# A change to a kernel

A Trainium2 kernel in Tile for eight cores. Each change is traced through the code before it is run; then its result is given, and at the end why.

## The inputs

From the reference program:

~~~python
D_MODEL = 1024
BATCH = 1
SEQ = 512
DEPTH = 1
HG_HEADS = 8
HG_DK = 128
HG_DV = 128
HG_WIDTH = HG_HEADS * HG_DK
HG_VWIDTH = HG_HEADS * HG_DV
HG_CHUNK = 64
NSA_HEADS = 16
NSA_KV = 4
NSA_GROUP = NSA_HEADS // NSA_KV
NSA_DH = 64
NSA_WIDTH = NSA_HEADS * NSA_DH
NSA_KVW = NSA_KV * NSA_DH
CMP_LEN = 32
CMP_STRIDE = 16
CMP_HIDDEN = 256
SEL_BLOCK = 64
SEL_TOPK = 16
WINDOW = 512
Q_BLOCK = 64
ROPE_THETA = 500000.0
ROPE_DIM = NSA_DH // 4
D_FF = 4 * D_MODEL
PLE_DIM = 256
EPS = 1e-6
NEG = -1e30
IN_SIZES = [HG_WIDTH, HG_WIDTH, HG_VWIDTH, HG_VWIDTH,
            NSA_WIDTH, 6 * NSA_KVW, 3 * NSA_HEADS,
            D_MODEL, D_MODEL]
N_IN = int(sum(IN_SIZES))
SPLIT_POINTS = [int(v) for v in np.cumsum(IN_SIZES)[:-1]]
kernel_name = "hybrid_hgrn2_nsa_sandwich_block"
_drawn_inputs = setup_float32
def setup_float32(seed: int = 0) -> dict:
    key = jax.random.key(0)
    k = jax.random.split(key, 24)
    f32 = jnp.float32
    nrm = lambda kk, shape, sc: jax.random.normal(kk, shape, f32) * sc
    gain = lambda kk, n: 1.0 + 0.05 * jax.random.normal(kk, (DEPTH, n), f32)
    return {
        "x": nrm(k[0], (BATCH, SEQ, D_MODEL), 1.0),
        "p": nrm(k[1], (DEPTH, BATCH, SEQ, PLE_DIM), 1.0),
        "w_in": nrm(k[2], (DEPTH, D_MODEL, N_IN), D_MODEL ** -0.5),
        "w_branch_a": nrm(k[3], (DEPTH, HG_VWIDTH, D_MODEL), HG_VWIDTH ** -0.5),
        "w_branch_b": nrm(k[4], (DEPTH, NSA_WIDTH, D_MODEL), NSA_WIDTH ** -0.5),
        "w_out": nrm(k[5], (DEPTH, D_MODEL, D_MODEL), D_MODEL ** -0.5),
        "norm_pre_mix": gain(k[6], D_MODEL),
        "norm_post_mix": gain(k[7], D_MODEL),
        "norm_pre_mlp": gain(k[8], D_MODEL),
        "norm_post_mlp": gain(k[9], D_MODEL),
        "hg_lb_logits": nrm(k[10], (DEPTH + 1, HG_WIDTH), 0.5),
        "hg_gnorm": gain(k[11], HG_DV),
        "cmp_pe_k": nrm(k[12], (DEPTH, CMP_LEN, NSA_DH), 0.1),
        "cmp_pe_v": nrm(k[13], (DEPTH, CMP_LEN, NSA_DH), 0.1),
        "cmp_wk1": nrm(k[14], (DEPTH, CMP_LEN * NSA_DH, CMP_HIDDEN), (CMP_LEN * NSA_DH) ** -0.5),
        "cmp_wk2": nrm(k[15], (DEPTH, CMP_HIDDEN, NSA_DH), CMP_HIDDEN ** -0.5),
        "cmp_wv1": nrm(k[16], (DEPTH, CMP_LEN * NSA_DH, CMP_HIDDEN), (CMP_LEN * NSA_DH) ** -0.5),
        "cmp_wv2": nrm(k[17], (DEPTH, CMP_HIDDEN, NSA_DH), CMP_HIDDEN ** -0.5),
        "w_up": nrm(k[18], (DEPTH, D_MODEL, D_FF), D_MODEL ** -0.5),
        "w_down": nrm(k[19], (DEPTH, D_FF, D_MODEL), D_FF ** -0.5),
        "w_ple": nrm(k[20], (DEPTH, PLE_DIM, D_MODEL), PLE_DIM ** -0.5),
        "w_ple_gate": nrm(k[21], (DEPTH, D_MODEL, D_MODEL), D_MODEL ** -0.5),
        "norm_ple": gain(k[22], D_MODEL),
    }
def setup_float32(seed=0):
    import zlib
    import numpy as np
    out = dict(_drawn_inputs(seed))
    spreads = {}
    factors = {'cmp_pe_k': 8.0}
    for name, (base, spread) in spreads.items():
        noise = np.random.default_rng([zlib.crc32(name.encode()), seed]).standard_normal(out[name].shape)
        drawn = base * np.exp(spread * noise) if base else spread * noise
        out[name] = jnp.asarray(drawn.astype(out[name].dtype))
    for name, factor in factors.items():
        out[name] = (out[name] * factor).astype(out[name].dtype)
    return out
def setup_inputs():
    return {k: jnp.asarray(v).astype(jnp.bfloat16) for k, v in setup_float32(0).items()}
~~~

## The kernel

This version passes the check below.

~~~python
import ml_dtypes
import numpy as np
from contextlib import ExitStack
import concourse.bass as bass
import concourse.tile as tile
from concourse import mybir
AF = mybir.ActivationFunctionType
OP = mybir.AluOpType
AX = mybir.AxisListType
BF = mybir.dt.bfloat16
F32 = mybir.dt.float32
I32 = mybir.dt.int32
U8 = mybir.dt.uint8
D = 1024
T = 512
TOK = 64
EPS = 1e-6
NEG = -1e30
CORES = ("core_a", "core_b", "hbm")
LEVELS = [256, 128, 64, 32, 16, 8, 4, 2, 1]
GROUPS = [list(range(8))]
KV = 454
def input_shard_spec():
    return {
        "x": (None, CORES, None),
        "p": (None, None, CORES, None),
        "w_in": (None, CORES, None),
        "hg_lb_logits": (None, CORES),
    }
def _tables():
    bf = ml_dtypes.bfloat16
    p = np.arange(128)
    ident = np.eye(128)
    sel = np.zeros((128, 2, 128))
    msk = np.zeros((128, 2, 128))
    for h in range(2):
        q = h * 64 + p % 64
        sel[p, h, q] = 1.0
        msk[:, h, :] = np.where(np.arange(128)[None, :] > q[:, None], NEG, 0.0)
    half = 8
    inv = (500000.0 ** (-np.arange(half) * 2.0 / 16)).astype(np.float32)
    ang = np.arange(T, dtype=np.float32)[None, :] * inv[:, None]
    cos, sin = np.cos(ang), np.sin(ang)
    c = np.ones((128, T))
    s = np.zeros((128, T))
    rot = np.zeros((128, 128))
    swap = np.zeros((128, 128))
    swap[p, (p + 64) % 128] = 1.0
    for b in range(2):
        for d in range(16):
            c[b * 64 + d] = cos[d % 8]
            s[b * 64 + d] = sin[d % 8]
        for d in range(8):
            rot[b * 64 + d + 8, b * 64 + d] = -1.0
            rot[b * 64 + d, b * 64 + d + 8] = 1.0
    cm = np.zeros((128, 4, 32))
    valid = np.zeros((128, 4))
    for i in range(4):
        tt = i * 128 + p
        cm[:, i, :] = np.where(16 * np.arange(32)[None, :] + 31 <= tt[:, None], 0.0, NEG)
        valid[:, i] = tt >= 31
    ones = np.full((128, 128), 1.0 / 1024)
    ss, tt = p[:, None], p[None, :]
    dec = []
    for L in LEVELS[2:]:
        same = (ss // (2 * L)) == (tt // (2 * L))
        sp, tp = ss % (2 * L), tt % (2 * L)
        dec.append(same & np.where(tp >= L, (sp >= L) & (sp <= tp), (sp > tp) & (sp < L)))
    dec += [ss <= tt, ss > tt, np.ones((128, 128))]
    main = np.concatenate([ident, ones], axis=1).astype(bf)
    rest = np.concatenate([sel.reshape(128, -1), msk.reshape(128, -1), rot, swap, cm.reshape(128, -1), valid]
                          + dec + [c, s], axis=1).astype(bf)
    masks = np.zeros((128, 7, 64), np.uint8)
    ss, tt = (p % 64)[:, None], np.arange(64)[None, :]
    for n, L in enumerate(LEVELS[3:]):
        same = (ss // (2 * L)) == (tt // (2 * L))
        masks[:, n, :] = same & ((ss // L) % 2 == 0) & ((tt // L) % 2 == 1)
    masks[:, 6, :] = ss == tt
    return main, rest, masks
def _weave(*gens):
    live = [list(g) for g in gens]
    first = live[0]
    while first in live:
        for g in list(live):
            for _ in range(g[1]):
                if next(g[0], "end") == "end":
                    live.remove(g)
                    break
def kernel(tc, ins, outs):
    nc = tc.nc
    out = outs[0]
    main_np, rest_np, mask_np = _tables()
    main_d = nc.inline_tensor(main_np, name="tbl_main")
    rest_d = nc.inline_tensor(rest_np, name="tbl_rest")
    mask_d = nc.inline_tensor(mask_np, name="tbl_mask")
    w_in = ins["w_in"][0]
    with ExitStack() as st:
        cst = st.enter_context(tc.tile_pool(name="cst", bufs=1))
        per = st.enter_context(tc.tile_pool(name="per", bufs=1))
        tmpl = st.enter_context(tc.tile_pool(name="tmpl", bufs=2))
        sml = st.enter_context(tc.tile_pool(name="sml", bufs=2))
        big = st.enter_context(tc.tile_pool(name="big", bufs=1))
        early = st.enter_context(ExitStack())
        wk = early.enter_context(tc.tile_pool(name="wk", bufs=1))
        tmp = early.enter_context(tc.tile_pool(name="tmp", bufs=2))
        sm = early.enter_context(tc.tile_pool(name="sm", bufs=2))
        stgs = early.enter_context(ExitStack())
        stg = stgs.enter_context(tc.tile_pool(name="stg", bufs=1, side="right"))
        sp_ = [sm]
        ps = st.enter_context(tc.tile_pool(name="ps", bufs=1, space=bass.MemoryType.PSUM))
        def psum(shape, dt=F32, tag="ps", bufs=6):
            return ps.tile(shape, dt, name=tag, tag=tag, bufs=bufs)
        sync = nc.sync
        x_own = wk.tile([64, D], BF, name="x_own")
        sync.dma_start(out=x_own[:], in_=ins["x"][0])
        st_a = stg.tile([128, 5, 8, 128], BF, name="st_a")
        st_f = st_a[:].rearrange("p j s f -> p (j s f)")
        main = cst.tile([128, 256], BF, name="main")
        nc.scalar.dma_start(out=main[:], in_=main_d[:, :])
        nr0 = cst.tile([8, 128], BF, name="nr0")
        sync.dma_start(out=nr0[:], in_=ins["norm_pre_mix"][0, :].rearrange("(k p) -> k p", p=128))
        sync.dma_start(out=st_f[:, 0:2048], in_=w_in[:, 0:2048])
        st_k = stg.tile([128, 1584], BF, name="st_k")
        sync.dma_start(out=st_k[:], in_=w_in[:, 5120:6704])
        nrm = cst.tile([34, 128], BF, name="nrm")
        st_g = stg.tile([128, 2, 8, 128], BF, name="st_g")
        rest = cst.tile([128, rest_np.shape[1]], BF, name="rest")
        masks = cst.tile([128, 7, 64], U8, name="masks")
        gw = cst.tile([128, 128], BF, name="gw")
        pe_t = wk.tile([32, 128], BF, name="pe_t")
        w1 = wk.tile([128, 32, 256], BF, name="w1")
        w2k = wk.tile([128, 2, 2, 64], BF, name="w2k")
        w2v = wk.tile([128, 2, 64], BF, name="w2v")
        p_own = wk.tile([64, 256], BF, name="p_own")
        w_ple = wk.tile([128, 2, D], BF, name="w_ple")
        def gated(dep, t_, src):
            flat, d = t_, dep
            while len(flat.shape) > 2:
                flat = flat[:, 0]
            while len(d.shape) > 2:
                d = d[:, 0]
            nc.vector.tensor_copy(flat[0:1, 0:1], d[0:1, 0:1])
            sync.dma_start(out=t_, in_=src)
        def bigload(dep, pool, src, bufs):
            t_ = pool.tile([128, 4096], BF, name="big", tag="big", bufs=bufs)
            v = t_[:].rearrange("p (a b) -> p a b", a=src.shape[1])
            if dep is None:
                sync.dma_start(out=v, in_=src)
            else:
                gated(dep, v, src)
            return v
        def rows(name, r):
            return ins[name][0].rearrange("(k p) n -> p k n", p=128)[:, r * 4:(r + 1) * 4, :]
        NB1 = 4
        ident, ones = main[:, 0:128], main[:, 128:256]
        o = [0]
        def take(n):
            a = rest[:, o[0]:o[0] + n]
            o[0] += n
            return a
        sel = take(256).rearrange("p (h q) -> p h q", h=2)
        msk = take(256).rearrange("p (h q) -> p h q", h=2)
        rot = take(128)
        swap = take(128)
        cmask = take(128).rearrange("p (i n) -> p i n", i=4)
        valid = take(4)
        dec = take(1280).rearrange("p (n t) -> p n t", t=128)
        rope = take(1024)
        def rsqrt(dst, x, n, np_=128):
            sm = sp_[0]
            def small(nm, dt=F32):
                return sm.tile([128, n], dt, name=f"rs_{nm}{n}")[0:np_]
            h, y, b = small("h"), small("y"), small("b", I32)
            nc.vector.tensor_scalar(h, x, -0.5, None, OP.mult)
            nc.vector.tensor_single_scalar(b, x.bitcast(I32), 1, OP.logical_shift_right)
            nc.vector.tensor_scalar(y.bitcast(I32), b, -1.0, float(0x5F3759DF), OP.mult, OP.add)
            for it in range(2):
                t1 = small("t")
                nc.vector.tensor_tensor(t1, y, y, OP.mult)
                nc.vector.tensor_tensor(t1, t1, h, OP.mult)
                d_ = dst if it == 1 else y
                nc.vector.scalar_tensor_tensor(d_, t1, 1.5, y, OP.add, OP.mult)
        ssq = sm.tile([64, 1], F32, name="ssq")
        junk = stg.tile([64, D], BF, name="junk")
        nc.scalar.activation(junk[:], x_own[:], AF.Square, accum_out=ssq[:])
        xv = sm.tile([64, 1], F32, name="xv")
        nc.vector.tensor_scalar(xv[:], ssq[:], 1.0 / D, EPS, OP.mult, OP.add)
        rs = sm.tile([64, 1], F32, name="rs0")
        rsqrt(rs[:], xv[:], 1, 64)
        xs = stg.tile([64, D], BF, name="xs")
        nc.vector.tensor_scalar(xs[:], x_own[:], rs[:], None, OP.mult)
        pn = psum([128, 8], BF)
        nc.tensor.transpose(pn[:], nr0[:], ident[0:8, 0:8])
        nw0 = cst.tile([128, 8], F32, name="nw0")
        nc.vector.tensor_copy(nw0[:], pn[:])
        pt = psum([128, 8, TOK], BF)
        for k in range(8):
            nc.tensor.transpose(pt[:, k, :], xs[:, k * 128:(k + 1) * 128], ident[0:64, 0:64])
        uo = stg.tile([128, 8, TOK], BF, name="uo")
        nc.vector.tensor_tensor(uo[:], pt[:], nw0[:].unsqueeze(2).to_broadcast([128, 8, TOK]), OP.mult)
        gated(uo[:], st_f[:, 2048:5120], w_in[:, 2048:5120])
        sync.dma_start(out=rest[:], in_=rest_d[:, :])
        sync.dma_start(out=masks[:], in_=mask_d[:, :, :])
        sync.dma_start(out=gw[:], in_=ins["hg_gnorm"][:].partition_broadcast(128))
        norm_names = ["norm_post_mix", "norm_pre_mlp", "norm_post_mlp", "norm_ple"]
        for n, nm in enumerate(norm_names):
            nc.scalar.dma_start(out=nrm[n * 8:(n + 1) * 8, :], in_=ins[nm][0, :].rearrange("(k p) -> k p", p=128))
        nc.scalar.dma_start(out=nrm[32:34, :], in_=ins["hg_lb_logits"][:, :])
        pn = psum([128, 34], BF)
        nc.tensor.transpose(pn[:], nrm[:], ident[0:34, 0:34])
        nw = cst.tile([128, 34], F32, name="nw")
        nc.vector.tensor_copy(nw[:], pn[:])
        st_v = stg.tile([128, 8, KV], BF, name="st_v")
        for h in range(2):
            dv = st_v[:].rearrange("p (g h) c -> p g h c", h=2)[:, :, h, :]
            sv = st_k[:, 0:1536].rearrange("p (t g d) -> p g t d", t=6, g=4)
            for at, ty, n in ((0, 0, 3), (192, 4, 1), (256, 2, 2), (384, 5, 1)):
                nc.vector.tensor_copy(dv[:, :, at:at + 64 * n].rearrange("p g (t d) -> p g t d", d=64), sv[:, :, ty:ty + n, :])
        nc.vector.tensor_copy(st_v[:, :, 448:454].rearrange("p s (t j) -> p s t j", j=2),
                              st_k[:, 1536:1584].rearrange("p (t s j) -> p s t j", t=3, j=2))
        wqf = wk.tile([128, 8, 2, 128], BF, name="wqf")
        wig = wk.tile([128, 8, 3, 128], BF, name="wig")
        wkv = wk.tile([128, 8, KV], BF, name="wkv")
        wgg = wk.tile([128, 8, 2, 128], BF, name="wgg")
        uT = wk.tile([128, 8, 8, TOK], BF, name="uT")
        with tc.collective(replica_groups=GROUPS, shared_outs=[wqf[:], wig[:], wkv[:], wgg[:], uT[:]], sems=5) as cc:
            s0, s1, s2, s3, s4 = cc.sems
            pj = "R p j S f -> S p R j f"
            i0 = cc.remote_dma_broadcast_einops(wqf[:], st_a[:, 0:2], remote_sem=s0, rearrange=pj)
            i4 = cc.remote_dma_broadcast_einops(uT[:], uo[:], remote_sem=s4, repeat="R p k f -> S p k R f")
            i2 = cc.remote_dma_broadcast_einops(wkv[:], st_v[:], remote_sem=s2, rearrange="R p S f -> S p R f")
            i1 = cc.remote_dma_broadcast_einops(wig[:], st_a[:, 2:5], remote_sem=s1, rearrange=pj)
            cc.wait_inc(s0, i0, acquire=[wqf[:]])
            cc.wait_inc(s4, i4, acquire=[uT[:]])
            cc.wait_inc(s2, i2, acquire=[wkv[:]])
            cc.wait_inc(s1, i1, acquire=[wig[:]])
            gated(st_a[:, 4], w1[0:64], ins["cmp_wk1"][0].rearrange("(l d) h -> d l h", d=64))
            sync.dma_start(out=w1[64:128], in_=ins["cmp_wv1"][0].rearrange("(l d) h -> d l h", d=64))
            sync.dma_start(out=pe_t[:, 0:64], in_=ins["cmp_pe_k"][0])
            sync.dma_start(out=pe_t[:, 64:128], in_=ins["cmp_pe_v"][0])
            for s_ in range(2):
                sync.dma_start(out=w2k[:, :, s_, :], in_=ins["cmp_wk2"][0].rearrange("(h p) d -> p h d", p=128))
            sync.dma_start(out=w2v[:], in_=ins["cmp_wv2"][0].rearrange("(h p) d -> p h d", p=128))
            sync.dma_start(out=p_own[:], in_=ins["p"][0, 0])
            sync.dma_start(out=st_g[:].rearrange("p j s f -> p (j s f)"), in_=w_in[:, 6704:8752])
            sync.dma_start(out=w_ple[:], in_=ins["w_ple"][0].rearrange("(k p) n -> p k n", p=128))
            i3 = cc.remote_dma_broadcast_einops(wgg[:], st_g[:], remote_sem=s3, rearrange=pj)
            cc.wait_inc(s3, i3, acquire=[wgg[:]])
        stgs.close()
        mid = st.enter_context(tc.tile_pool(name="mid", bufs=1, side="right", reuse_waits="tile"))
        lbd = sm.tile([128, 1], F32, name="lbd")
        nc.vector.tensor_tensor(lbd[:], nw[:, 32:33], nw[:, 33:34], OP.subtract)
        lbt = sm.tile([128, 1], F32, name="lbt")
        nc.scalar.activation(lbt[:], lbd[:], AF.Tanh, scale=0.5)
        lbA = cst.tile([128, 1], F32, name="lbA")
        lbB = cst.tile([128, 1], F32, name="lbB")
        lbN = cst.tile([128, 1], F32, name="lbN")
        nc.vector.tensor_scalar(lbA[:], lbt[:], 0.25, 0.75, OP.mult, OP.add)
        nc.vector.tensor_scalar(lbB[:], lbt[:], -0.25, 0.25, OP.mult, OP.add)
        nc.vector.tensor_scalar(lbN[:], lbB[:], -1.0, None, OP.mult)
        at_d = wk.tile([128, 4, 128], BF, name="at_d")
        nc.gpsimd.memset(at_d[:], 0.0)
        cd = wk.tile([128, 4, 64], BF, name="cd")
        nc.gpsimd.memset(cd[:], 0.0)
        kcT = wk.tile([128, T + 16], BF, name="kcT")
        nc.gpsimd.memset(kcT[:, T:], 0.0)
        vblk = wk.tile([64, 128], BF, name="vblk")
        nc.gpsimd.memset(vblk[:], 0.0)
        def proj(lhs):
            pp = psum([128, T])
            for k in range(8):
                nc.tensor.matmul(pp[:], lhs(k), uT[:, k].rearrange("p r f -> p (r f)"), start=(k == 0), stop=(k == 7))
            return pp
        pf = proj(lambda k: wqf[:, k, 1, :])
        thf = wk.tile([128, T], F32, name="thf")
        nc.scalar.activation(thf[:], pf[:], AF.Tanh, scale=0.5)
        pq = proj(lambda k: wqf[:, k, 0, :])
        thq = wk.tile([128, T], F32, name="thq")
        nc.scalar.activation(thq[:], pq[:], AF.Tanh, scale=0.5)
        lgf = wk.tile([128, T], F32, name="lgf")
        nc.scalar.activation(lgf[:], thf[:], AF.Ln, bias=lbA[:], scale=lbB[:])
        lhi = wk.tile([128, T], BF, name="lhi")
        nc.vector.tensor_copy(lhi[:], lgf[:])
        llo = wk.tile([128, T], BF, name="llo")
        nc.vector.tensor_tensor(llo[:], lgf[:], lhi[:], OP.subtract)
        kh = wk.tile([128, T], BF, name="kh")
        nc.vector.tensor_scalar(kh[:], thf[:], lbN[:], lbB[:], OP.mult, OP.add)
        qh = wk.tile([128, T], BF, name="qh")
        nc.vector.scalar_tensor_tensor(qh[:], thq[:], 1.0, pq[:], OP.add, OP.mult)
        def roped(pp, scale, nm):
            raw = wk.tile([128, T], BF, name=f"raw_{nm}")
            nc.scalar.activation(raw[:], pp[:], AF.Copy, scale=scale)
            pr = psum([128, T])
            nc.tensor.matmul(pr[:], rot, raw[:], start=True, stop=True)
            a = tmp.tile([128, T], BF, name="rp_a", bufs=1)
            nc.vector.tensor_tensor(a[:], raw[:], rope[:, 0:T], OP.mult)
            b = tmp.tile([128, T], BF, name="rp_b", bufs=1)
            nc.vector.tensor_tensor(b[:], pr[:], rope[:, T:2 * T], OP.mult)
            r = wk.tile([128, T], BF, name=f"rp_{nm}")
            nc.vector.tensor_tensor(r[:], a[:], b[:], OP.add)
            return raw, r
        _, kA = roped(proj(lambda k: wkv[:, k, 128:256]), 1.0, "k")
        lT = wk.tile([128, 2, 4, 128], BF, name="lT")
        for h, src in enumerate((lhi, llo)):
            ptl = psum([128, 4, 128], BF)
            for i in range(4):
                nc.tensor.transpose(ptl[:, i, :], src[:, i * 128:(i + 1) * 128], ident)
            nc.vector.tensor_copy(lT[:, h], ptl[:])
        pkc = proj(lambda k: wkv[:, k, 0:128])
        nc.scalar.activation(kcT[:, 0:T], pkc[:], AF.Copy)
        pkB = psum([128, T])
        nc.tensor.matmul(pkB[:], swap, kA[:], start=True, stop=True)
        kB = wk.tile([128, T], BF, name="kB")
        nc.scalar.activation(kB[:], pkB[:], AF.Copy)
        qraw, qr = roped(proj(lambda k: wig[:, k, 2, :]), 0.125, "q")
        v_i = wk.tile([128, 4, 128], BF, name="v_i")
        v_s = wk.tile([128, 4, 128], BF, name="v_s")
        gs = wk.tile([128, 4, 128], F32, name="gs")
        g6 = wk.tile([128, 4, 6], F32, name="g6")
        gwf = cst.tile([128, 128], F32, name="gwf")
        CQ = 0.5 * 128 ** -0.5
        nc.vector.tensor_scalar(gwf[:], gw[:], 0.5 * 0.5 * CQ, None, OP.mult)
        zg = per.tile([128, 8, 2, TOK], BF, name="zg")
        msg_g = per.tile([128, 8, 2, TOK], BF, name="msg_g")
        msg = per.tile([128, 8, 2, TOK], BF, name="msg")
        def gen_tok():
            for i in range(4):
                pt = psum([128, 390])
                lw = [uT[:, k, 2 * i:2 * i + 2, :].rearrange("p r f -> p (r f)") for k in range(8)]
                for k in range(8):
                    nc.tensor.matmul(pt[:, 0:256], lw[k], wig[:, k, 0:2, :].rearrange("p j f -> p (j f)"), start=(k == 0), stop=(k == 7))
                for k in range(8):
                    nc.tensor.matmul(pt[:, 256:390], lw[k], wkv[:, k, 320:454], start=(k == 0), stop=(k == 7))
                nc.vector.tensor_copy(v_i[:, i, :], pt[:, 0:128])
                nc.scalar.activation(v_s[:, i, :], pt[:, 256:384], AF.Copy)
                tg = tmp.tile([128, 128], F32, name="tg")
                nc.scalar.activation(tg[:], pt[:, 128:256], AF.Tanh, scale=0.5)
                nc.vector.scalar_tensor_tensor(gs[:, i, :], tg[:], 1.0, pt[:, 128:256], OP.add, OP.mult)
                t6 = sm.tile([128, 6], F32, name="t6")
                nc.scalar.activation(t6[:], pt[:, 384:390], AF.Tanh, scale=0.5)
                nc.vector.tensor_scalar(g6[:, i, :], t6[:], 0.25, 0.25, OP.mult, OP.add)
                yield
            nc.gpsimd.tensor_tensor(gs[:], gs[:], gwf[:].unsqueeze(1).to_broadcast([128, 4, 128]), OP.mult)
        def gen_gates():
            for j in range(2):
                pg = proj(lambda k: wgg[:, k, j, :])
                nc.scalar.activation(msg_g[:, :, j, :], pg[:].rearrange("p (s t) -> p s t", s=8), AF.Tanh, scale=0.5)
                yield
        def gen_hgrn():
            at_o = wk.tile([128, 6, 128], BF, name="at_o")
            def diag(zq, zk, n):
                pd = psum([128, 4, 64])
                for i in range(4):
                    for b in range(2):
                        c = slice(i * 128 + b * 64, i * 128 + b * 64 + 64)
                        nc.tensor.matmul(pd[b * 64:b * 64 + 64, i, :], zk[:, c], zq[:, c], start=True, stop=True)
                nc.vector.copy_predicated(cd[:], masks[:, n, :].unsqueeze(1).to_broadcast([128, 4, 64]), pd[:])
            def scores(L):
                n = LEVELS.index(L)
                pdd = psum([128, 4, 128])
                for i in range(4):
                    if L >= 128:
                        tabs = [(i, 7 if (i * 128 // L) % 2 else 8)]
                        if L == 256 and i in (0, 3):
                            tabs.append((1 if i == 0 else 2, 9))
                    else:
                        tabs = [(i, n - 2)]
                    ops = [(a, w, h) for a, w in tabs for h in range(2)]
                    for m, (a, w, h) in enumerate(ops):
                        nc.tensor.matmul(pdd[:, i, :], lT[:, h, a, :], dec[:, w, :], start=(m == 0), stop=(m == len(ops) - 1))
                e = tmp.tile([128, T], BF, name="lv_e")
                nc.scalar.activation(e[:], pdd[:].rearrange("p a b -> p (a b)"), AF.Exp)
                z = tmp.tile([128, T], BF, name="lv_z")
                v4 = lambda a: a.rearrange("p (n h l) -> p n h l", h=2, l=L)
                ev, zv, qv, kv = v4(e[:]), v4(z[:]), v4(qh[:]), v4(kh[:])
                nc.vector.tensor_tensor(zv[:, :, 1, :], ev[:, :, 1, :], qv[:, :, 1, :], OP.mult)
                nc.vector.tensor_tensor(zv[:, :, 0, :], ev[:, :, 0, :], kv[:, :, 0, :], OP.mult)
                return z
            def apply(L, z):
                n = LEVELS.index(L)
                if L == 256:
                    po = psum([128, 2, 256])
                    for s_ in range(2):
                        nc.tensor.matmul(po[:, s_, :], z[:, s_ * 128:(s_ + 1) * 128], z[:, 256:512], start=True, stop=True)
                    nc.vector.tensor_copy(at_o[:, 0:4, :].rearrange("p a b -> p (a b)"), po[:].rearrange("p a b -> p (a b)"))
                elif L == 128:
                    po = psum([128, 2, 128])
                    for s_ in range(2):
                        nc.tensor.matmul(po[:, s_, :], z[:, s_ * 256:s_ * 256 + 128], z[:, s_ * 256 + 128:s_ * 256 + 256], start=True, stop=True)
                    nc.vector.tensor_copy(at_o[:, 4:6, :], po[:])
                elif L == 64:
                    po = psum([64, 4, 64])
                    for i in range(4):
                        nc.tensor.matmul(po[:, i, :], z[:, i * 128:i * 128 + 64], z[:, i * 128 + 64:i * 128 + 128], start=True, stop=True)
                    nc.vector.tensor_copy(at_d[0:64, :, 64:128], po[:])
                else:
                    diag(z, z, n - 3)
            diag(qh, kh, 6)
            prev = None
            for L in LEVELS:
                z = scores(L)
                yield
                if prev:
                    apply(*prev)
                    yield
                prev = (L, z)
            apply(*prev)
            for b in range(2):
                nc.vector.tensor_copy(at_d[b * 64:b * 64 + 64, :, b * 64:b * 64 + 64], cd[b * 64:b * 64 + 64])
            yield
            off = {(0, 2): 0, (0, 3): 1, (1, 2): 2, (1, 3): 3, (0, 1): 4, (2, 3): 5}
            po = psum([128, 4, 128], tag="acc", bufs=2)
            for i in range(4):
                for s_ in range(i + 1):
                    a = at_d[:, i, :] if s_ == i else at_o[:, off[(s_, i)], :]
                    nc.tensor.matmul(po[:, i, :], a, v_i[:, s_, :], start=(s_ == 0), stop=(s_ == i))
            yield
            ss4 = sm.tile([128, 4], F32, name="ss4")
            for i in range(4):
                junk2 = tmp.tile([128, 128], BF, name="junk2")
                nc.scalar.activation(junk2[:], po[:, i, :], AF.Square, accum_out=ss4[:, i:i + 1])
            yield
            xv4 = sm.tile([128, 4], F32, name="xv4")
            nc.vector.tensor_scalar(xv4[:], ss4[:], CQ * CQ / 128, EPS, OP.mult, OP.add)
            rs4 = sm.tile([128, 4], F32, name="rs4")
            rsqrt(rs4[:], xv4[:], 4)
            ya = wk.tile([128, 4, 128], BF, name="ya")
            for i in range(4):
                nc.vector.scalar_tensor_tensor(ya[:, i, :], po[:, i, :], rs4[:, i:i + 1], gs[:, i, :], OP.mult, OP.mult)
            yield
            pt = psum([128, T], BF)
            for i in range(4):
                nc.tensor.transpose(pt[:, i * 128:(i + 1) * 128], ya[:, i, :], ident)
            nc.vector.tensor_copy(msg[:, :, 0, :], pt[:].rearrange("p (s t) -> p s t", s=8))
        pcT = wk.tile([64, 4, 128], BF, name="pcT")
        def gen_cmp():
            pp = psum([128, 32], BF)
            nc.tensor.transpose(pp[:], pe_t[:], ident[0:32, 0:32])
            peT = wk.tile([128, 32], BF, name="peT")
            nc.vector.tensor_copy(peT[:], pp[:])
            blk = wk.tile([128, 32, 32], BF, name="blk")
            kc2 = kcT[:].rearrange("p (n l) -> p l n", l=16)
            for r in range(2):
                nc.gpsimd.tensor_tensor(blk[:, 16 * r:16 * r + 16, :], kc2[:, :, r:32 + r],
                                        peT[:, 16 * r:16 * r + 16].unsqueeze(2).to_broadcast([128, 16, 32]), OP.add)
            yield
            hx = wk.tile([128, 4, 32], F32, name="hx")
            for hh in range(2):
                ph = [psum([128, 32]) for _ in range(2)]
                for l in range(32):
                    for kv in range(2):
                        nc.tensor.matmul(ph[kv][:], w1[kv * 64:(kv + 1) * 64, l, hh * 128:(hh + 1) * 128],
                                         blk[kv * 64:(kv + 1) * 64, l, :], start=(l == 0), stop=(l == 31), skip_group_check=True)
                for kv in range(2):
                    nc.vector.tensor_copy(hx[:, kv * 2 + hh, :], ph[kv][:])
                yield
            hx2 = wk.tile([128, 4, 32], F32, name="hx2")
            nc.vector.tensor_tensor(hx2[:], hx[:], hx[:], OP.mult)
            nc.vector.tensor_scalar(hx2[:], hx2[:], 0.044715, 1.0, OP.mult, OP.add)
            nc.vector.tensor_tensor(hx2[:], hx2[:], hx[:], OP.mult)
            hth = wk.tile([128, 4, 32], F32, name="hth")
            nc.scalar.activation(hth[:], hx2[:], AF.Tanh, scale=0.7978845608028654)
            nc.vector.tensor_scalar(hx[:], hx[:], 0.5, None, OP.mult)
            yield
            hgk = wk.tile([128, 2, 32], BF, name="hgk")
            nc.vector.scalar_tensor_tensor(hgk[:], hth[:, 0:2], 1.0, hx[:, 0:2], OP.add, OP.mult)
            hgv = wk.tile([128, 2, 2, 32], BF, name="hgv")
            for s_ in range(2):
                nc.vector.scalar_tensor_tensor(hgv[:, :, s_, :], hth[:, 2:4], 1.0, hx[:, 2:4], OP.add, OP.mult)
            pk = psum([128, 32])
            for hh in range(2):
                nc.tensor.matmul(pk[:], w2k[:, hh].rearrange("p a b -> p (a b)"), hgk[:, hh, :],
                                 start=(hh == 0), stop=(hh == 1))
            kcmp = wk.tile([128, 32], BF, name="kcmp")
            nc.vector.tensor_copy(kcmp[:], pk[:])
            pv = psum([64, 64])
            for hh in range(2):
                nc.tensor.matmul(pv[:], hgv[:, hh].rearrange("p a b -> p (a b)"), w2v[:, hh, :],
                                 start=(hh == 0), stop=(hh == 1))
            nc.vector.tensor_copy(vblk[0:32, 0:64], pv[0:32, :])
            nc.vector.tensor_copy(vblk[32:64, 64:128], pv[32:64, :])
            yield
            psc = [psum([128, 4, 32]) for _ in range(2)]
            for i in range(4):
                for j in range(2):
                    nc.tensor.matmul(psc[j][:, i, :], qraw[64 * j:64 * j + 64, i * 128:(i + 1) * 128], kcmp[64 * j:64 * j + 64, :],
                                     start=True, stop=True)
            sc = wk.tile([128, 4, 2, 32], F32, name="sc")
            for j in range(2):
                nc.vector.tensor_tensor(sc[:, :, j, :], psc[j][:], cmask, OP.add)
            mx = sm.tile([128, 8], F32, name="mx8")
            sc8 = sc[:].rearrange("p i j n -> p (i j) n")
            nc.vector.tensor_reduce(mx[:], sc8, AX.X, OP.max)
            nc.vector.tensor_tensor(sc8, sc8, mx[:].unsqueeze(2).to_broadcast([128, 8, 32]), OP.subtract)
            nc.scalar.activation(sc8, sc8, AF.Exp)
            yield
            rsum = sm.tile([128, 8], F32, name="rsum8")
            nc.vector.tensor_reduce(rsum[:], sc8, AX.X, OP.add)
            cf = sm.tile([128, 8], F32, name="cf8")
            nc.vector.reciprocal(cf[:], rsum[:])
            cf42 = cf[:].rearrange("p (i j) -> p i j", j=2)
            nc.vector.tensor_tensor(cf42, cf42, g6[:, :, 0:2], OP.mult)
            nc.vector.tensor_tensor(cf42, cf42, valid.unsqueeze(2).to_broadcast([128, 4, 2]), OP.mult)
            pcm = wk.tile([128, 4, 64], BF, name="pcm")
            nc.vector.tensor_tensor(pcm[:].rearrange("p i (j n) -> p (i j) n", j=2), sc8,
                                    cf[:].unsqueeze(2).to_broadcast([128, 8, 32]), OP.mult)
            ppc = psum([64, 4, 128], BF)
            for i in range(4):
                nc.tensor.transpose(ppc[:, i, :], pcm[:, i, :], ident)
            nc.vector.tensor_copy(pcT[:], ppc[:])
        def gen_att():
            def soft(i, ty):
                nk = (i + 1) * 128
                pbs, rsm = [], sm.tile([128, 2], F32, name="rsm", bufs=3)
                for j in range(2):
                    hs = slice(64 * j, 64 * j + 64)
                    kr = kA if j == ty else kB
                    pS = psum([128, T])
                    nc.tensor.matmul(pS[:, 0:nk], qr[hs, i * 128:(i + 1) * 128], kr[hs, 0:nk], start=True, stop=False)
                    for h in range(2):
                        nc.tensor.matmul(pS[:, i * 128:nk], sel[hs, h, :], msk[hs, h, :], start=False, stop=(h == 1))
                    nm = sm.tile([128, 1], F32, name="nm", bufs=4)
                    nc.vector.tensor_reduce(nm[:], pS[:, 0:nk], AX.X, OP.max, negate=True)
                    pb = tmp.tile([128, T], BF, name="pb", bufs=6)
                    nc.scalar.activation(pb[:, 0:nk], pS[:, 0:nk], AF.Exp, bias=nm[:], accum_out=rsm[:, j:j + 1])
                    pbs.append(pb)
                return i, ty, pbs, rsm
            def trans(i, ty, pbs, rsm):
                nk = (i + 1) * 128
                coef = sm.tile([128, 2], F32, name="coef", bufs=3)
                nc.vector.reciprocal(coef[:], rsm[:])
                nc.vector.tensor_tensor(coef[:], coef[:], g6[:, i, 2 + 2 * ty:4 + 2 * ty], OP.mult)
                pT = psum([128, 8, 128], BF)
                for j in range(2):
                    nc.vector.tensor_scalar(pbs[j][:, 0:nk], pbs[j][:, 0:nk], coef[:, j:j + 1], None, OP.mult)
                    for kt in range(i + 1):
                        nc.tensor.transpose(pT[:, j * (i + 1) + kt, :], pbs[j][:, kt * 128:(kt + 1) * 128], ident)
                pTs = tmp.tile([128, 8, 128], BF, name="pTs")
                n2 = 2 * (i + 1)
                if ty == 0:
                    nc.vector.tensor_copy(pTs[:, 0:n2, :], pT[:, 0:n2, :])
                else:
                    nc.scalar.activation(pTs[:, 0:n2, :], pT[:, 0:n2, :], AF.Copy)
                return i, ty, pTs
            ybs = {}
            def av(i, ty, pTs):
                if ty == 0:
                    ybs[i] = psum([128, 128], tag="acc", bufs=2)
                yb = ybs[i]
                for j in range(2):
                    for kt in range(i + 1):
                        nc.tensor.matmul(yb[64 * j:64 * j + 64, :], v_s[:, kt, ty * 64:(ty + 1) * 64], pTs[:, j * (i + 1) + kt, :],
                                         start=(ty == 0 and kt == 0), stop=False, skip_group_check=True)
                if ty == 1:
                    nc.tensor.matmul(yb[:], vblk[:], pcT[:, i, :], start=False, stop=True, skip_group_check=True)
                    nc.scalar.activation(msg[:, 2 * i:2 * i + 2, 1, :], yb[:].rearrange("p (s t) -> p s t", s=2), AF.Copy)
            units = [(i, ty) for i in (0, 1, 2, 3) for ty in range(2)]
            a, b = [], []
            for u in units + [None, None]:
                if u:
                    a.append(soft(*u))
                    yield
                if len(a) > (1 if u else 0):
                    b.append(trans(*a.pop(0)))
                    yield
                if len(b) > (1 if u else 0):
                    av(*b.pop(0))
                    yield
            while b:
                av(*b.pop(0))
                yield
        def gen_own():
            pxo = psum([128, 8, TOK], BF)
            for k in range(8):
                nc.tensor.transpose(pxo[:, k, :], x_own[:, k * 128:(k + 1) * 128], ident[0:64, 0:64])
            nc.vector.tensor_copy(hT[:], pxo[:])
            yield
            ppo = psum([128, 2, TOK], BF)
            for k in range(2):
                nc.tensor.transpose(ppo[:, k, :], p_own[:, k * 128:(k + 1) * 128], ident[0:64, 0:64])
            pT_own = wk.tile([128, 2, TOK], BF, name="pT_own")
            nc.vector.tensor_copy(pT_own[:], ppo[:])
            yield
            ppw = psum([128, 8, TOK])
            for n in range(8):
                for k in range(2):
                    nc.tensor.matmul(ppw[:, n, :], w_ple[:, k, n * 128:(n + 1) * 128], pT_own[:, k, :], start=(k == 0), stop=(k == 1))
            nc.scalar.activation(pw[:], ppw[:], AF.Copy)
        hT = per.tile([128, 8, TOK], F32, name="hT")
        pw = per.tile([128, 8, TOK], F32, name="pw")
        hg = gen_hgrn()
        wa, wb, wo = [], [], []
        def gen_load():
            for r in range(2):
                wa.append(bigload(w_ple[:] if r == 0 else None, big, rows("w_branch_a", r), NB1))
                yield
            for r in range(2):
                wb.append(bigload(None, big, rows("w_branch_b", r), NB1))
                yield
            for r in range(2):
                wo.append(bigload(None, mid, rows("w_out", r), 3))
                yield
        ld = gen_load()
        for _ in ld:
            pass
        _weave((gen_tok(), 1), (hg, 1))
        _weave((gen_cmp(), 1), (hg, 1))
        _weave((gen_own(), 1), (hg, 1))
        _weave((gen_gates(), 1), (hg, 1))
        zy = per.tile([128, 8, 2, TOK], BF, name="zy")
        with tc.collective(replica_groups=GROUPS, shared_outs=[zg[:]], sems=1) as cc:
            (r_,) = cc.sems
            inc = cc.remote_dma_broadcast_einops(zg[:], msg_g[:], remote_sem=r_, rearrange="R p S j f -> S p R j f")
            cc.wait_inc(r_, inc, acquire=[zg[:]])
        _weave((gen_att(), 1), (hg, 1))
        for _ in hg:
            pass
        with tc.collective(replica_groups=GROUPS, shared_outs=[zy[:]], sems=1) as cc:
            (r_,) = cc.sems
            inc = cc.remote_dma_broadcast_einops(zy[:], msg[:], remote_sem=r_, rearrange="R p S j f -> S p R j f")
            cc.wait_inc(r_, inc, acquire=[zy[:]])
        early.close()
        sp_[0] = sml
        late = st.enter_context(tc.tile_pool(name="late", bufs=1, reuse_waits="tile"))
        big2 = st.enter_context(tc.tile_pool(name="big2", bufs=1, reuse_waits="tile"))
        wup_src = ins["w_up"][0].rearrange("(k p) n -> p k n", p=128)
        NB2 = 12
        wup = [bigload(None, big2, wup_src[:, :, c * 512:(c + 1) * 512], NB2) for c in range(8)]
        wdn = [bigload(None, big2, rows("w_down", r), NB2) for r in range(8)]
        wpg = [bigload(None, big, rows("w_ple_gate", r), NB1) for r in range(2)]
        def gemm_half(w, rhs, half):
            pp_ = psum([128, 4, TOK])
            for n in range(4):
                c = (half * 4 + n) * 128
                for k in range(8):
                    nc.tensor.matmul(pp_[:, n, :], w[k // 4][:, k % 4, c:c + 128], rhs(k), start=(k == 0), stop=(k == 7))
            return pp_
        def nwb(n, half):
            return nw[:, n * 8 - 8 + half * 4:n * 8 - 8 + half * 4 + 4].unsqueeze(2).to_broadcast([128, 4, TOK])
        def halves(t_, half):
            return t_[:, half * 4:half * 4 + 4, :]
        def meansq(sqs):
            pm = psum([128, TOK])
            for k in range(8):
                nc.tensor.matmul(pm[:], ones, sqs[k // 4][:, k % 4, :], start=(k == 0), stop=(k == 7))
            return pm
        def bcast(a):
            return a.unsqueeze(1).to_broadcast([128, 4, TOK])
        mg = late.tile([128, 8, TOK], BF, name="mg")
        for half in range(2):
            pa = gemm_half(wa, lambda k: zy[:, k, 0, :], half)
            pb_ = gemm_half(wb, lambda k: zy[:, k, 1, :], half)
            m1 = tmpl.tile([128, 4, TOK], BF, name="m1")
            m2 = tmpl.tile([128, 4, TOK], BF, name="m2")
            nc.vector.scalar_tensor_tensor(m1[:], zg[:, half * 4:half * 4 + 4, 0, :], 1.0, pa[:], OP.add, OP.mult)
            nc.vector.scalar_tensor_tensor(m2[:], zg[:, half * 4:half * 4 + 4, 1, :], 1.0, pb_[:], OP.add, OP.mult)
            nc.vector.tensor_tensor(halves(mg, half), m1[:], m2[:], OP.add)
        def post_norm(pos, wn, pre=None):
            sqs, vals = [], []
            for half in range(2):
                sq = tmpl.tile([128, 4, TOK], BF, name="sq")
                nc.scalar.activation(sq[:], pos[half], AF.Square)
                sqs.append(sq)
                pv_ = tmpl.tile([128, 4, TOK], F32, name="pvw")
                nc.vector.tensor_tensor(pv_[:], pos[half], nwb(wn, half), OP.mult)
                vals.append(pv_)
            return vals, meansq(sqs)
        pos = [gemm_half(wo, lambda k: mg[:, k, :], half)[:] for half in range(2)]
        vals, pm = post_norm(pos, 1)
        xv = sml.tile([128, TOK], F32, name="xvt")
        nc.vector.tensor_scalar(xv[:], pm[:], EPS, None, OP.add)
        rs = sml.tile([128, TOK], F32, name="rst")
        rsqrt(rs[:], xv[:], TOK)
        hw = late.tile([128, 8, TOK], BF, name="hw")
        sqs = []
        for half in range(2):
            nc.vector.tensor_tensor(vals[half][:], vals[half][:], bcast(rs[:]), OP.mult)
            nc.vector.tensor_tensor(halves(hT, half), halves(hT, half), vals[half][:], OP.add)
            nc.vector.tensor_tensor(halves(hw, half), halves(hT, half), nwb(2, half), OP.mult)
            sq = tmpl.tile([128, 4, TOK], BF, name="sq")
            nc.scalar.activation(sq[:], halves(hT, half), AF.Square)
            sqs.append(sq)
        pm = meansq(sqs)
        r2 = late.tile([128, TOK], F32, name="r2")
        xv = sml.tile([128, TOK], F32, name="xvt")
        nc.vector.tensor_scalar(xv[:], pm[:], EPS, None, OP.add)
        nc.vector.reciprocal(r2[:], xv[:])
        r4 = late.tile([128, TOK], F32, name="r4")
        nc.vector.tensor_tensor(r4[:], r2[:], r2[:], OP.mult)
        ff = late.tile([128, 32, TOK], BF, name="ff")
        for c in range(8):
            pu = psum([128, 4, TOK])
            for n in range(4):
                for k in range(8):
                    nc.tensor.matmul(pu[:, n, :], wup[c][:, k, n * 128:(n + 1) * 128], hw[:, k, :], start=(k == 0), stop=(k == 7))
            ru = tmpl.tile([128, 4, TOK], BF, name="ru")
            nc.scalar.activation(ru[:], pu[:], AF.Relu)
            nc.vector.tensor_tensor(ff[:, c * 4:(c + 1) * 4, :], ru[:], ru[:], OP.mult)
        pd = psum([128, 8, TOK], tag="acc", bufs=2)
        for k in range(32):
            for n in range(8):
                nc.tensor.matmul(pd[:, n, :], wdn[k // 4][:, k % 4, n * 128:(n + 1) * 128], ff[:, k, :],
                                 start=(k == 0 and n == 0), stop=(k == 31), skip_group_check=True)
        pos = [pd[:, 0:4, :], pd[:, 4:8, :]]
        vals, pm = post_norm(pos, 3)
        xv = sml.tile([128, TOK], F32, name="xvt")
        nc.vector.tensor_tensor(xv[:], pm[:], r4[:], OP.mult)
        nc.vector.tensor_scalar(xv[:], xv[:], EPS, None, OP.add)
        rs = sml.tile([128, TOK], F32, name="rst")
        rsqrt(rs[:], xv[:], TOK)
        nc.vector.tensor_tensor(rs[:], rs[:], r2[:], OP.mult)
        hb = late.tile([128, 8, TOK], BF, name="hb")
        for half in range(2):
            nc.vector.tensor_tensor(vals[half][:], vals[half][:], bcast(rs[:]), OP.mult)
            nc.vector.tensor_tensor(halves(hT, half), halves(hT, half), vals[half][:], OP.add)
            nc.vector.tensor_copy(halves(hb, half), halves(hT, half))
        sqs, es = [], []
        for half in range(2):
            pg = gemm_half(wpg, lambda k: hb[:, k, :], half)
            th = tmpl.tile([128, 4, TOK], F32, name="thp")
            nc.scalar.activation(th[:], pg[:], AF.Tanh, scale=0.5)
            e = tmpl.tile([128, 4, TOK], F32, name="e_ple")
            nc.vector.scalar_tensor_tensor(e[:], th[:], 1.0, halves(pw, half), OP.add, OP.mult)
            sq = tmpl.tile([128, 4, TOK], BF, name="sq")
            nc.scalar.activation(sq[:], e[:], AF.Square)
            sqs.append(sq)
            nc.vector.tensor_tensor(e[:], e[:], nwb(4, half), OP.mult)
            es.append(e)
        pm = meansq(sqs)
        xv = sml.tile([128, TOK], F32, name="xvt")
        nc.vector.tensor_scalar(xv[:], pm[:], 0.25, EPS, OP.mult, OP.add)
        rs = sml.tile([128, TOK], F32, name="rst")
        rsqrt(rs[:], xv[:], TOK)
        nc.vector.tensor_scalar(rs[:], rs[:], 0.5, None, OP.mult)
        fin = late.tile([128, 8, TOK], BF, name="fin")
        pfo = psum([128, 4, 128], BF)
        osb = late.tile([128, 512], BF, name="osb")
        for half in range(2):
            nc.vector.tensor_tensor(es[half][:], es[half][:], bcast(rs[:]), OP.mult)
            nc.vector.tensor_tensor(halves(fin, half), halves(hT, half), es[half][:], OP.add)
            for k in range(4):
                nc.tensor.transpose(pfo[half * 64:half * 64 + 64, k, :], fin[:, half * 4 + k, :], ident)
        nc.vector.tensor_copy(osb[:], pfo[:].rearrange("p a b -> p (a b)"))
        every = late.tile([128, 8, 512], BF, name="every")
        with tc.collective(replica_groups=GROUPS, shared_outs=[every[:]], sems=1) as cc:
            (r_,) = cc.sems
            inc = cc.remote_dma_broadcast_einops(every[:], osb[:], remote_sem=r_, repeat="R p f -> S p R f")
            cc.wait_inc(r_, inc, acquire=[every[:]])
        ov = out[0].rearrange("(r t) (h d) -> h t r d", t=64, h=2)
        for h in range(2):
            sync.dma_start(out=ov[h], in_=every[h * 64:h * 64 + 64])
~~~

## The check

Each version is built for the chip and then run in the instruction-level simulator with its race detector on. The run must end, and the outputs must be finite and agree with the reference within bounds. A version can fail by a data race, a semaphore race, a deadlock, NaN or inf, wrong values, a read of memory that it has not written, or a refusal by the build. The simulator fills memory that was never written with NaN and refuses most reads of bytes that still belong to an earlier tile. Tile gives a tile its slot at its first write; tiles of one tag take their slots in the order in which the code first writes them, while other ready work may be reordered; a deadlock over slots is found when the kernel is built.

## Change 1, to the kernel above

~~~diff
--- before.py
+++ after.py
@@ -199,13 +199,13 @@
         uo = stg.tile([128, 8, TOK], BF, name="uo")
         nc.vector.tensor_tensor(uo[:], pt[:], nw0[:].unsqueeze(2).to_broadcast([128, 8, TOK]), OP.mult)
         gated(uo[:], st_f[:, 2048:5120], w_in[:, 2048:5120])
-        sync.dma_start(out=rest[:], in_=rest_d[:, :])
-        sync.dma_start(out=masks[:], in_=mask_d[:, :, :])
-        sync.dma_start(out=gw[:], in_=ins["hg_gnorm"][:].partition_broadcast(128))
+        gated(uo[:], rest[:], rest_d[:, :])
+        gated(uo[:], masks[:], mask_d[:, :, :])
+        gated(uo[:], gw[:], ins["hg_gnorm"][:].partition_broadcast(128))
         norm_names = ["norm_post_mix", "norm_pre_mlp", "norm_post_mlp", "norm_ple"]
         for n, nm in enumerate(norm_names):
-            nc.scalar.dma_start(out=nrm[n * 8:(n + 1) * 8, :], in_=ins[nm][0, :].rearrange("(k p) -> k p", p=128))
-        nc.scalar.dma_start(out=nrm[32:34, :], in_=ins["hg_lb_logits"][:, :])
+            gated(uo[:], nrm[n * 8:(n + 1) * 8, :], ins[nm][0, :].rearrange("(k p) -> k p", p=128))
+        gated(uo[:], nrm[32:34, :], ins["hg_lb_logits"][:, :])
         pn = psum([128, 34], BF)
         nc.tensor.transpose(pn[:], nrm[:], ident[0:34, 0:34])
         nw = cst.tile([128, 34], F32, name="nw")
@@ -235,15 +235,15 @@
             cc.wait_inc(s2, i2, acquire=[wkv[:]])
             cc.wait_inc(s1, i1, acquire=[wig[:]])
             gated(st_a[:, 4], w1[0:64], ins["cmp_wk1"][0].rearrange("(l d) h -> d l h", d=64))
-            sync.dma_start(out=w1[64:128], in_=ins["cmp_wv1"][0].rearrange("(l d) h -> d l h", d=64))
-            sync.dma_start(out=pe_t[:, 0:64], in_=ins["cmp_pe_k"][0])
-            sync.dma_start(out=pe_t[:, 64:128], in_=ins["cmp_pe_v"][0])
+            gated(st_a[:, 4], w1[64:128], ins["cmp_wv1"][0].rearrange("(l d) h -> d l h", d=64))
+            gated(st_a[:, 4], pe_t[:, 0:64], ins["cmp_pe_k"][0])
+            gated(st_a[:, 4], pe_t[:, 64:128], ins["cmp_pe_v"][0])
             for s_ in range(2):
-                sync.dma_start(out=w2k[:, :, s_, :], in_=ins["cmp_wk2"][0].rearrange("(h p) d -> p h d", p=128))
-            sync.dma_start(out=w2v[:], in_=ins["cmp_wv2"][0].rearrange("(h p) d -> p h d", p=128))
-            sync.dma_start(out=p_own[:], in_=ins["p"][0, 0])
-            sync.dma_start(out=st_g[:].rearrange("p j s f -> p (j s f)"), in_=w_in[:, 6704:8752])
-            sync.dma_start(out=w_ple[:], in_=ins["w_ple"][0].rearrange("(k p) n -> p k n", p=128))
+                gated(st_a[:, 4], w2k[:, :, s_, :], ins["cmp_wk2"][0].rearrange("(h p) d -> p h d", p=128))
+            gated(st_a[:, 4], w2v[:], ins["cmp_wv2"][0].rearrange("(h p) d -> p h d", p=128))
+            gated(st_a[:, 4], p_own[:], ins["p"][0, 0])
+            gated(st_a[:, 4], st_g[:].rearrange("p j s f -> p (j s f)"), w_in[:, 6704:8752])
+            gated(st_a[:, 4], w_ple[:], ins["w_ple"][0].rearrange("(k p) n -> p k n", p=128))
             i3 = cc.remote_dma_broadcast_einops(wgg[:], st_g[:], remote_sem=s3, rearrange=pj)
             cc.wait_inc(s3, i3, acquire=[wgg[:]])
         stgs.close()
@@ -592,13 +592,13 @@
         wa, wb, wo = [], [], []
         def gen_load():
             for r in range(2):
-                wa.append(bigload(w_ple[:] if r == 0 else None, big, rows("w_branch_a", r), NB1))
+                wa.append(bigload(w_ple[:], big, rows("w_branch_a", r), NB1))
                 yield
             for r in range(2):
-                wb.append(bigload(None, big, rows("w_branch_b", r), NB1))
+                wb.append(bigload(w_ple[:], big, rows("w_branch_b", r), NB1))
                 yield
             for r in range(2):
-                wo.append(bigload(None, mid, rows("w_out", r), 3))
+                wo.append(bigload(w_ple[:], mid, rows("w_out", r), 3))
                 yield
         ld = gen_load()
         for _ in ld:
@@ -627,7 +627,7 @@
         NB2 = 12
         wup = [bigload(None, big2, wup_src[:, :, c * 512:(c + 1) * 512], NB2) for c in range(8)]
         wdn = [bigload(None, big2, rows("w_down", r), NB2) for r in range(8)]
-        wpg = [bigload(None, big, rows("w_ple_gate", r), NB1) for r in range(2)]
+        wpg = [bigload(w_ple[:], big, rows("w_ple_gate", r), NB1) for r in range(2)]
         def gemm_half(w, rhs, half):
             pp_ = psum([128, 4, TOK])
             for n in range(4):
~~~

### Trace

1. The diff in order.
   - Hunk 1: the loads of `rest`, `masks`, `gw`, four 8-row slices of `nrm` and `nrm[32:34]` become `gated(uo[:], ...)`. Each adds a VectorE copy of one element; the `nrm` loads move from the scalar queue to the sync queue.
   - Hunk 2: inside the first collective, nine load statements (`w1[64:128]`, two of `pe_t`, `w2k` run twice, `w2v`, `p_own`, `st_g`, `w_ple`) become `gated(st_a[:, 4], ...)`.
   - Hunk 3: five `bigload` calls that had `None` (one of `wa`, two of `wb`, two of `wo`) now take `w_ple[:]` as `dep`.
   - Hunk 4: both `wpg` loads take `w_ple[:]` as `dep`, after `early.close()`.
   - No pool, tag, semaphore or `bufs` count changes.

2. What does `gated` emit? It narrows both views with `flat[:, 0]` until they have two dims, then runs `nc.vector.tensor_copy(flat[0:1, 0:1], d[0:1, 0:1])`, then `sync.dma_start(out=t_, in_=src)`. The copy writes the first partition of the destination view. The DMA overwrites that same element, so a write-after-write dependency holds the DMA behind the copy, and the copy waits for whoever wrote `d`. The final bytes are the DMA's.

3. Hunk 1, whole tiles. `rest[:]` and `gw[:]` are two-dimensional bf16, giving `[0:1, 0:1]` at partition 0. `masks[:]` is `[128, 7, 64]` U8; one pass of the loop gives `[128, 64]`, and the copy converts one bf16 value to uint8. `uo[:]` is `[128, 8, 64]`, becoming `[128, 64]`. It is written by the `tensor_tensor` just above, before every new read. The garbage uint8 element is replaced by the DMA before any `copy_predicated` reads it. No fault here.

4. Hunk 1, the `nrm` slices, run by hand.
   - n=0: `nrm[0:8, :]`, the copy writes partition 0, column 0.
   - n=1: `nrm[8:16, :]`, `flat[0:1, 0:1]` is partition 8.
   - n=2: partition 16.
   - n=3: partition 24.
   - Last: `nrm[32:34, :]`, partition 32.

   Before the change only DMAs addressed rows 8, 16 and 24. A DMA is written by descriptors to any partition; here VectorE must start an output there.

5. Is a VectorE output starting at partition 8 a legal operand? The Trainium skill (SBUF page) says that a compute operand carries one start address and a channel count, with the partitions coming from dim 0 alone. The VectorE page counts start partitions by quadrants of 32. Neither page spells out which starts are accepted. Among the compute operands of the version that passes: VectorE starts at `vblk[0:32]`, `vblk[32:64]`, `cd[b * 64:...]`, `at_d[0:64]`; TensorE starts at `kv * 64` and `64 * j`. All are 0, 32 or 64. Partitions 8, 16 and 24 are the first compute operands of this kernel to start inside a quadrant. A builder that takes engine starts only on quadrant boundaries stops at n=1, while the kernel is still being traced. The pages do not settle that rule, so this is a strong suspicion of refusal, and the question stays open.

6. Does the changed queue do harm? `nrm`'s consumer is `nc.tensor.transpose(pn[:], nrm[:], ...)`, which depends on all five DMAs through the tile. Rows 0 to 33 are all covered by 4 × 8 + 2 = 34 rows. Data dependencies survive the queue move.

7. Hunk 2. `st_a[:, 4]` is `[128, 8, 128]`, reduced to `[128, 128]`, element `[0, 0]`. Its bytes come from `gated(uo[:], st_f[:, 2048:5120], ...)`: slice 4 covers columns 4096 to 5119 of `st_f`, so it is written. The broadcast `i1` only reads `st_a[:, 2:5]`, and two reads do not conflict. The destination starts are:
   - `w1[64:128]`: partition 64.
   - `pe_t[:, 0:64]` and `pe_t[:, 64:128]`: partition 0, columns 0 and 64.
   - `w2k[:, :, s_, :]`: three dims, reduced to `[128, 64]`, partition 0.
   - `w2v`, `w_ple`: three dims, partition 0; `p_own` and `st_g` two dims, partition 0.

   The dtypes are all bf16. The wait structure stays acyclic: `st_a` is loaded before the collective and none of these copies waits on `s3`. The last gate feeds `st_g`, then `i3`. `stg` is still open until `stgs.close()`, so both `st_a` and `st_g` are live. This hunk closes.

8. Hunk 3. `w_ple` is written by its gated load inside the collective and lives in `wk`, which is open until `early.close()`. `gen_load` is run to the end straight after it is made, so all six copies read live, written bytes. The target `big` tile is `[128, 4096]`, viewed as `[128, 4, 1024]`; the write is at partition 0, column 0. Four slots of `big` hold `wa` and `wb`, and `mid` has three for `wo`'s two. The first write to each slot is now the VectorE copy, in the same order as before. No slot is asked for beyond the count.

9. Hunk 4. `early.close()` ends `wk`, `tmp` and `sm`. After it the code opens `late` and `big2`, which take over the released space, and issues eight `wup` and eight `wdn` loads. Only then comes `wpg = [bigload(w_ple[:], big, ...)]`, whose `gated` reads `w_ple[0:1, 0, 0:1]`. Who owns those bytes then? `w_ple` is a `wk` tile and has been given up. `late`'s tiles total about 18 KiB and `big2` is 12 × 8192 = 98304 bytes, so the region is reused widely. Nothing on the page writes `w_ple` again.

10. Could that read be harmless because only one scratch element is copied? The value is indeed overwritten by the DMA, so the numbers would not suffer. The access itself is still to a tile whose pool has closed. Either the builder rejects a use after release, or the simulator meets a read through a dead name of bytes given to other tiles. This holds for both trips, r=0 and r=1. It is a certain defect on every schedule, independent of step 5.

11. Weighing. The loads in hunks 2 and 3 are sound gates. Two places remain: VectorE writes starting at partitions 8, 16 and 24, met early while the kernel is being traced, and a read of `w_ple` after `early.close()`, met later in the same trace. The first would be a refusal by the build. The second is either a refusal or a read of memory belonging to another tile. As both can be caught at build and the earlier one precedes any simulated instruction, a refusal by the build is the forecast, with the stale read second.

Verdict before the run: the build refuses it (chance of passing: 4 in 100).

### Result

The version was refused by the build.

~~~text
AssertionError: TensorCopy output 0 (nrm_134) accesses 1 partitions starting at partition 8; an SBUF/PSUM operand of a non-DMA instruction must start at partition 0 (up to 128 partitions), 64 (up to 64) or 32 or 96 (up to 32)
~~~

## Trying a fix

Step 5 found this: `nrm_134` at partition 8 is its n=1 copy, and starts 16 and 24 would follow. One gate over `nrm[0:32, 0:1]` starts at 0. Steps 9 and 10 found the closed `w_ple`; `pw`, computed from it and held in `per`, replaces it.

~~~diff
--- before.py
+++ after.py
@@ -204,6 +204,7 @@
         gated(uo[:], gw[:], ins["hg_gnorm"][:].partition_broadcast(128))
         norm_names = ["norm_post_mix", "norm_pre_mlp", "norm_post_mlp", "norm_ple"]
+        nc.vector.tensor_copy(nrm[0:32, 0:1], uo[0:32, 0, 0:1])
         for n, nm in enumerate(norm_names):
-            gated(uo[:], nrm[n * 8:(n + 1) * 8, :], ins[nm][0, :].rearrange("(k p) -> k p", p=128))
+            sync.dma_start(out=nrm[n * 8:(n + 1) * 8, :], in_=ins[nm][0, :].rearrange("(k p) -> k p", p=128))
         gated(uo[:], nrm[32:34, :], ins["hg_lb_logits"][:, :])
         pn = psum([128, 34], BF)
@@ -628,5 +629,5 @@
         wup = [bigload(None, big2, wup_src[:, :, c * 512:(c + 1) * 512], NB2) for c in range(8)]
         wdn = [bigload(None, big2, rows("w_down", r), NB2) for r in range(8)]
-        wpg = [bigload(w_ple[:], big, rows("w_ple_gate", r), NB1) for r in range(2)]
+        wpg = [bigload(pw[:], big, rows("w_ple_gate", r), NB1) for r in range(2)]
         def gemm_half(w, rhs, half):
             pp_ = psum([128, 4, TOK])
~~~

The single copy covers 32 partitions from 0, and each `nrm` load overwrites eight of its elements, so all four stay gated; `nrm[32:34]` starts legally at 32. `pw` is live and written before the `wpg` gates. The risk is those VectorE first writes: they wait for `wa` slots whose readers stand later in the code, so other ready work must pass them. The same slot waits held for the DMAs, which favours a pass. Chance of passing: 77 in 100.

The patched version passed the check.

The pass confirms the gate at partition 0 and shows that the VectorE first writes of `wpg` build; it was not run on a chip. The patch cures the fault for the check and keeps every `nrm` load gated. The try's "Steps 9 and 10 found the closed `w_ple`" names no shown fault: the build stopped earlier, and no run tested that edit alone. `pw` gives up the direct wait on `w_ple` for a longer one, through its computation.

## Why change 1 failed

The deciding rule is in the message: a non-DMA operand has to start on a boundary of 32 partitions, and the start fixes how many it may span. `gated` puts such an operand on whatever slice it is given. Before the change the `nrm` rows were loaded by plain `dma_start`, to which the rule does not apply. In the patched version only DMA operands start at partitions 8, 16 and 24; the one VectorE copy that reaches those rows starts at partition 0 and spans 32.

On a chip. The build refuses this version, so no program exists and nothing reaches a chip.

The trace in hindsight. The forecast was right, decided by steps 4 and 5: n=1 puts a VectorE output at partition 8. The result settles step 5's open doubt about which starts are accepted.

Step 10 is false: "a certain defect on every schedule". Of pool tiles that share bytes, as tiles of `late` and `big2` do with those of the closed `wk`, Tile makes the first write of a later one wait for the last use that it sees of those written earlier. The two `wpg` copies are uses of `w_ple`, so its bytes are kept until they have read; the closing of `wk` in the code does not end its life. Step 9's "has been given up" fails with it, and step 11 repeats the false fault. The try took it over: replacing `w_ple` by `pw` was not needed for that reason.

Step 4's "only DMAs addressed rows 8, 16 and 24" holds for operand starts alone: the transpose of `nrm[:]` reads those rows too, from a start at 0. Step 1's "nine load statements" is eight statements making nine loads, since `w2k` stands in a loop of two. Step 7's "The last gate feeds `st_g`, then `i3`" is false: the last gate before `i3` loads `w_ple`, and the one for `st_g` stands just before it; the step's conclusion does not change.

To carry over. When a plain DMA load is replaced by a helper that first touches the destination with a compute engine, work out the start partition of every destination slice: the message allows non-DMA operands to start only at 0, 32, 64 or 96, and to span at most 128, 32, 64 or 32 partitions from there, while the DMA loads of the passing kernel start at 8, 16 and 24 too.
